# A change to a kernel

A Trainium2 kernel in raw Bass. Each change is traced through the code before it is run; then its result is given, and at the end why.

## The inputs

From the reference program:

~~~python
D_MODEL = 1024
BATCH = 1
SEQ = 128
DEPTH = 2
DEC_BATCH = 1
DEC_SEQ = 512
PAST_LEN = 128
GRID_W = 64
N_ATT_LAYERS = (DEPTH + 1) // 2
N_SSD_LAYERS = DEPTH // 2
EPS = 1e-6
MIX_W = D_MODEL
DA_HEADS = 4
DA_HD = 64
DA_QK_W = DA_HEADS * 2 * DA_HD
DA_V_W = DA_HEADS * 2 * DA_HD
POOL_W = MIX_W - DA_V_W
POOL_WINDOWS = (2, 4, 8, 16)
POOL_GROUPS = 4
POOL_GC = POOL_W // POOL_GROUPS
ATT_IN_W = 2 * DA_QK_W + DA_V_W + POOL_W
Q_BLOCK = 128
ROPE_THETA = 10000.0
ROPE_NF = DA_HD // 4
SSD_DI = 2 * D_MODEL
SSD_HEADDIM = 64
SSD_HEADS = SSD_DI // SSD_HEADDIM
SSD_GROUPS = 4
SSD_STATE = 128
SSD_CONV = 3
SSD_CHUNK = 128
SSD_XBC_W = SSD_DI + 2 * SSD_GROUPS * SSD_STATE
SSD_IN_W = SSD_DI + SSD_XBC_W + 2 * SSD_HEADS
D_FF = 2816
FFN_CONV = 3
kernel_name = "hybrid_diffusion_diffattn_pool_ssd_step"
~~~

The reference program's inputs, by name, type and shape:

~~~text
x_prompt: float32 [1, 128, 1024]
x_sample: float32 [1, 512, 1024]
cache_k: float32 [1, 1, 128, 4, 2, 64]
cache_v: float32 [1, 1, 128, 4, 128]
state_ssm_fwd: float32 [1, 1, 32, 64, 128]
state_ssm_bwd: float32 [1, 1, 32, 64, 128]
c: float32 [1, 1024]
c_ctx: float32 [1024]
ada_w: float32 [2, 1024, 6144]
ada_b: float32 [2, 6144]
norm_mix_g: float32 [2, 1024]
norm_ffn_g: float32 [2, 1024]
att_w_in: float32 [1, 1024, 2048]
att_lambda: float32 [1, 4, 64]
att_subln_g: float32 [1, 128]
pool_w: float32 [1, 4, 128, 128]
pool_scale: float32 [1, 512]
att_w_out: float32 [1, 1024, 1024]
ssd_w_in: float32 [1, 1024, 5184]
ssd_conv_w: float32 [1, 3, 3072]
ssd_conv_b: float32 [1, 3072]
ssd_dt_bias: float32 [1, 2, 32]
ssd_a_log: float32 [1, 2, 32]
ssd_d: float32 [1, 32]
ssd_norm_g: float32 [1, 2048]
ssd_w_out: float32 [1, 2048, 1024]
ffn_w_up: float32 [2, 1024, 5632]
ffn_conv_w: float32 [2, 3, 5632]
ffn_conv_b: float32 [2, 5632]
ffn_w_down: float32 [2, 2816, 1024]
final_norm_g: float32 [1024]
~~~

## The kernel

This version passes the check below. Parts that the changes do not touch are left out, as marked.

~~~python
import math
from contextlib import ExitStack
import numpy as np
import concourse.bass as bass
from concourse import mybir
F32 = mybir.dt.float32
F32R = mybir.dt.float32r
ALU = mybir.AluOpType
ACT = mybir.ActivationFunctionType
AXX = mybir.AxisListType.X
P = 128
D = 1024
# ... lines 13 to 19 left out
CHUNKS = 1 + NS // P
# ... lines 21 to 27 left out
GROUPS = 4
GH = 8
# ... lines 30 to 50 left out
PARAM_AT = {}
# ... lines 52 to 59 left out
    after = {}
# ... lines 61 to 65 left out
        for kind in ("rotq", "rotk", "trk"):
# ... lines 67 to 81 left out
    after[(15, 3)] = after.get((15, 3), []) + [("out", 0), ("out", 1)] + after.pop((16, 0)) + [("out", 2), ("pool", 3)]
# ... lines 83 to 94 left out
    for ev in schedule:
        if ev[0] in readers:
# ... lines 97 to 103 left out
def ssd_schedule():
    after = {}
# ... lines 106 to 110 left out
    for g in range(GROUPS):
# ... lines 112 to 120 left out
        for c in range(CHUNKS):
# ... lines 122 to 127 left out
            put(*slots[at - (0 if (g, c) == (GROUPS - 1, 1) else 2)], "seg", g, c)
            put(*slots[at + 2], "yd", g, c)
        put(*slots[10], "stT", g)
        if g == GROUPS - 1:
            for i, ks in ((6, (0, 1, 2, 3)), (10, (4, 5, 6)), (13, (7, 8, 9)), (16, (10, 11))):
                for k in ks:
                    put(*slots[i], "ynorm", g, k)
            for k, i in enumerate((9, 10, 11, 11, 13, 14, 14, 16, 17, 17, 19, 20)):
                put(*slots[i], "yout", g, k)
# ... lines 137 to 157 left out
class Steps:
    def __init__(self, eng, sem):
        self.eng, self.sem, self.n, self.off = eng, sem, 0, 0
# ... lines 161 to 163 left out
    def wait(self):
        self.eng.wait_ge(self.sem, self.off + self.n)
# ... lines 166 to 170 left out
def bc(ap, at, n):
    shape = list(ap.shape)
    return ap.unsqueeze(at).broadcast_to(shape[:at] + [n] + shape[at:])
def build(nc, A, O):
    with ExitStack() as ctx:
# ... lines 176 to 292 left out
        R = a("R", [P, 2, GH, P])
# ... lines 294 to 300 left out
        dt, acs, dec, wst, eacs = (a(n, [P, CHUNKS, 64]) for n in ("dt", "acs", "dec", "wst", "eacs"))
# ... lines 302 to 304 left out
        cbm = a("cbm", [P, 2, P])
# ... lines 306 to 313 left out
        R_mid = at("R_mid", [P, 2, GH, P], F32, aligned(g_at + 12 * W * 4))[0]
        R_last = at("R_last", [P, 2, GH, P], F32, aligned(h_at + 12 * W * 4))[0]
        N_MID, N_ALL = CHUNKS * (GROUPS - 1), CHUNKS * GROUPS
        def row_home(n):
            if n < N_MID:
                return (R, R_mid)[n % 2]
            return (R, R_last)[(n - N_MID) % 2]
        def row_before(n):
            return n - 1 if n == N_MID else n - 2
        def rows_in(n, d_):
            if n < N_MID:
                return (R_in, RM_in)[n % 2][d_], 16 * (n // 2 + 1)
            i = n - N_MID
            return (RL_in[d_], 16 * (i // 2 + 1)) if i % 2 else (R_in[d_], 16 * (-(-N_MID // 2) + i // 2 + 1))
# ... lines 328 to 356 left out
        def bank(b, n=512, o=0):
            return ps[:, 512 * b + o:512 * b + o + n]
        def sem(name):
            return ctx.enter_context(nc.semaphore(name))
# ... lines 361 to 382 left out
        memset_done = sem("memset_done")
        xt_ps = sem("xt_ps")
        xt_done = sem("xt_done")
        wdt_hi_done = sem("wdt_hi_done")
        lam_e = sem("lam_e")
        abc_done = sem("abc_done")
        lam_s = sem("lam_s")
        sv_moved = sem("sv_moved")
        ada_mm = sem("ada_mm")
        ada_rows = sem("ada_rows")
        ada_cols = sem("ada_cols")
        mod_done = sem("mod_done")
        sq_added = sem("sq_added")
        y_added = sem("y_added")
        sq_ready = sem("sq_ready")
        ss_done = sem("ss_done")
        ms_done = sem("ms_done")
        root_done = sem("root_done")
        diag_done = sem("diag_done")
        rb_done = sem("rb_done")
        t_done = sem("t_done")
        gain_done = sem("gain_done")
        shift_hi = sem("shift_hi")
        shift_lo = sem("shift_lo")
        raw_ready = sem("raw_ready")
        ffn_v = sem("ffn_v")
        h_hi_done = sem("h_hi_done")
        h_ready = sem("h_ready")
        att_mm = sem("att_mm")
        att_free_act = sem("att_free_act")
        att_free_dve = sem("att_free_dve")
        q_roped = sem("q_roped")
        k_roped = sem("k_roped")
        smax = sem("smax")
        att_a = sem("att_a")
        o_sqd = sem("o_sqd")
        o_root = sem("o_root")
        o_dg = sem("o_dg")
        o_hi = sem("o_hi")
        pool_y = sem("pool_y")
        pool_hi = sem("pool_hi")
        g_ready = sem("mix_ready")
        ffn_id = sem("ffn_id")
        ffn_silu = sem("ffn_silu")
        hm_done = sem("hm_done")
        ffn_hi = sem("ffn_hi")
        f_ready = sem("ffn_ready")
        dtT_mm = sem("dtT_mm")
        dtT_copied = sem("dtT_copied")
        dt_xb = sem("dt_xb")
        dt_exp = sem("dt_exp")
        da_done = sem("da_done")
        acs_done = sem("acs_done")
        tot_w = sem("tot_w")
        acs_exp = sem("acs_exp")
        ssd_mm = sem("ssd_mm")
        ssd_free_act = sem("ssd_free_act")
        ssd_free_dve = sem("ssd_free_dve")
        conv_id = sem("conv_id")
        conv_silu = sem("conv_silu")
        xw_done = sem("xw_done")
        st_done = sem("st_done")
        seg_exp = sem("seg_exp")
        W_done = sem("W_done")
        y_done = sem("y_done")
        yn_hi = sem("yn_hi")
        y_ready = sem("y_ready")
        y_sqd = sem("y_sqd")
        y_ss = sem("y_ss")
        yr_ms = sem("yr_ms")
        yr_root = sem("yr_root")
        yr_dg = sem("yr_dg")
        yr_rb = sem("yr_rb")
        rbs_done = sem("rbs_done")
        fin_ps = sem("fin_ps")
        fin_y = sem("fin_y")
        so_x = sem("so_x")
        da_read = sem("da_read")
        pmat_in = sem("pmat_in")
        y_stored = [sem("y_stored0"), sem("y_stored1")]
        block = ctx.enter_context(nc.Block())
        def pcol(name, i=0):
            return par[:, PARAM_AT[name] + i:PARAM_AT[name] + i + 1]
        def modc(layer, j, k, s):
            i = layer * 48 + j * 8 + k
            return mod[:, i, s:s + 1]
        def h_done(n, k):
            return h_ready, 8 * n + k + 1
        def rrow(n):
            return rbs if n else rrow_att
        def sums(n):
            return sums0[:, :] if n == 0 else sums_[:, :]
        def acc_free(a_):
            ends = acc_ends[a_]
            return (acc_free_act if ends[0] == "act" else acc_free_dve), ends[1]
        acc_ends, count = [], {"act": 0, "dve": 0}
        for a_ in range(A_F1 + FFN_TILES):
            who = "dve"
            if A_E <= a_ < A_O and (a_ - A_E) % 10 >= 6:
                who = "act"
            count[who] += 1
            acc_ends.append((who, count[who]))
        def dve_accs(a_):
            assert acc_ends[a_][0] == "dve"
            return acc_ends[a_][1]
        def y_squares(k):
            return y_sums[:, :] if k == 0 else (y_sq if k < 12 else y_sq_end)[k % 2][:, 0:W]
        def att_end(key):
            who, n = ATT_END[ATT_USE[key]]
            return (att_free_act if who == "act" else att_free_dve), n
        def ssd_end(key):
            who, n = SSD_END[SSD_USE[key]]
            return (ssd_free_act if who == "act" else ssd_free_dve), n
        def att_col(t):
            return (t % 3) * 512 + (t // 3) * P if t < 12 else 1536 + (t - 12) * P
        def ssd_tile(e):
            g, i = divmod(e, 10)
            return ("b", 16 + g) if i == 0 else ("c", 20 + g) if i == 1 else ("x", 4 * g + i - 2) if i < 6 else \
                ("z", 4 * g + i - 6)
        def ssd_col(e):
            kind, m = ssd_tile(e)
            return m * P if kind == "z" else DI + m * P
        kp = "(k p) m -> p k m"
        w_att = A["att_w_in"][0].rearrange(kp, p=P)
        w_ao = A["att_w_out"][0].rearrange(kp, p=P)
        w_ssd = A["ssd_w_in"][0].rearrange(kp, p=P)
# ... lines 509 to 524 left out
        def _(sp):
# ... lines 526 to 673 left out
            def row_loads(n, d_):
                g, c = divmod(n, CHUNKS)
                if n == N_MID + 1:
# ... lines 677 to 679 left out
                src = scr_acs[c, 32 * d_ + g * GH:32 * d_ + (g + 1) * GH, :]
                sp.dma_start(row_home(n)[:, d_, :, :], src.partition_broadcast(P)).then_inc(rows_in(n, d_)[0], 16)
            def state_loads(g):
                if g:
                    sp.wait_ge(ssd_mm, SSD_USE[("init", g - 1, 1)] + 1)
                for d_, name in enumerate(("state_ssm_fwd", "state_ssm_bwd")):
                    src = A[name][0, 0, g * GH:(g + 1) * GH].rearrange("(q r) p n -> (r p) q n", r=2)
                    sp.dma_start(st_in[:, d_, :, :], src).then_inc(st_in_dma, 16)
            def state_stores(g):
                for d_, name in enumerate(("new_state_fwd", "new_state_bwd")):
                    dst = O[name][0, 0, g * GH:(g + 1) * GH].rearrange("(q r) p n -> (r p) q n", r=2)
                    sp.wait_ge(*ssd_end(("stT", g, d_)))
                    sp.dma_start(dst, st_out[:, :, :]).then_inc(st_stored, 16)
            def beside(tile):
                for ev in SSD:
                    if SSD_TILE[ev] != tile:
                        continue
                    if ev[0] == "init" and ev[2] == 1 and ev[1] + 1 < GROUPS:
                        state_loads(ev[1] + 1)
                    if ev[0] == "yd":
                        n = CHUNKS * ev[1] + ev[2]
                        after = () if n == N_MID - 2 else (n + 1, n + 2) if n in (N_MID - 1, N_MID) else (n + 2,)
                        for i in after if n != N_MID - 1 else (n + 1,):
# ... lines 703 to 748 left out
        def _(pool):
            nc.gpsimd.memset(ones[:, :], 1.0).then_inc(ones_done, 1)
            def split(j, t, i, k):
# ... lines 752 to 762 left out
                for n_, (a_, b_) in enumerate(cuts):
                    pool.wait_ge(w_hi_done, 2 * t + (1 + n_))
                    ins = nc.gpsimd.tensor_tensor(w_lo[j % 2][:, a_:b_, :], raw[j][:, a_:b_, :],
                                                  w_hi[j % 2][:, a_:b_, :].bitcast(F32), ALU.subtract)
# ... lines 767 to 779 left out
        def _(pe):
# ... lines 781 to 889 left out
            for ev in ATT:
                kind = ev[0]
                if kind == "mm":
# ... lines 893 to 907 left out
                    continue
                if kind == "mix":
                    continue
                if kind == "out":
                    out_first(OUT_FIRST[2 * ev[1]:2 * ev[1] + 2])
                    continue
                if kind == "S":
# ... lines 915 to 929 left out
                    continue
                b = att_begin(ev)
                if kind == "ada":
                    ada_steps((8 + 2 * ev[1], 9 + 2 * ev[1]), b).then_inc(att_mm, 1)
                    continue
                if kind == "turn":
                    ada_turn(ev[1], b).then_inc(att_mm, 1)
                    continue
# ... lines 938 to 1053 left out
            def ssd_begin(key):
                u = SSD_USE[key]
                if u >= 4:
                    who, n = SSD_END[u - 4]
                    pe.wait_ge(ssd_free_act if who == "act" else ssd_free_dve, n)
                return 4 + u % 4
            for ev in SSD:
                kind = ev[0]
                if kind == "mm":
# ... lines 1063 to 1080 left out
                    continue
                if kind == "dtT":
# ... lines 1083 to 1087 left out
                    continue
                if kind == "sum":
# ... lines 1090 to 1098 left out
                    continue
                if kind == "acsT":
                    pe.wait_ge(acs_done, 1)
                    for i in range(2):
                        b = ssd_begin(ev + (i,))
                        for c in (range(4) if i == 0 else (4,)):
                            ins = tr(bank(b, P, P * (c % 4))[0:64, :], acs[:, c, :], ident)
                        ins.then_inc(ssd_mm, 1)
                    continue
                g = ev[1]
                if kind == "seg":
                    continue
                if kind == "yout":
# ... lines 1112 to 1148 left out
                elif kind == "yd":
                    b = ssd_begin(ev)
                    for d_ in range(2):
                        pe.wait_ge(W_done, 2 * (CHUNKS * g + ev[2]) + d_ + 1)
                        for r in range(GH):
                            half = HD * (r % 2)
                            ins = mm(bank(b, P, (r // 2) * P)[half:half + HD, :], xdt[:, d_, r * HD:(r + 1) * HD],
                                     row_home(CHUNKS * g + ev[2])[:, d_, r, :], start=d_ == 0 and r < 2, stop=False, skip_group_check=True)
# ... lines 1157 to 1215 left out
        def _(act):
            A_ = nc.scalar.activation
            step = Steps(act, act_step)
            SCALE = HD ** -0.5
# ... lines 1220 to 1241 left out
            def high(n, k):
                act.wait_ge(gain_done, n + 1)
                hi, _ = h_at_k(n, k)
                for s_, cols in SEGS:
                    ins = A_(hi[:, cols], xT[:, k, cols], ACT.Copy, scale=gain1[:, n, k, s_:s_ + 1])
# ... lines 1247 to 1258 left out
            A_(a_bc[:, :], a_bc[:, :], ACT.Exp).then_inc(abc_done, 1)
            act.wait_ge(lam_s, 1)
            A_(small[:, 18:20], small[:, 16:18], ACT.Exp).then_inc(lam_e, 1)
# ... lines 1262 to 1264 left out
            for ev in ATT:
                kind = ev[0]
                if kind == "mm":
                    _, t, q = ev
                    if q == 3 and t < 12:
# ... lines 1270 to 1272 left out
                        for s_, cols in SEGS:
                            ins = A_(buf[:, cols], buf[:, cols], ACT.Identity, bias=buf[:, NP_ + s_:NP_ + s_ + 1])
                        ins.then_inc(raw_ready, 1)
                    continue
# ... lines 1277 to 1289 left out
                elif kind == "S":
                    _, h, j = ev
                    n = 5 * h + j
                    for c in range(2):
# ... lines 1294 to 1299 left out
                        A_(prob[j % 2][:, c, 0:P if j == 0 else KEYS], src, ACT.Exp, bias=small[:, i:i + 1],
                           scale=SCALE, accum_out=small[:, i + 4:i + 5]).then_inc(att_free_act, 1)
# ... lines 1302 to 1357 left out
            def ffn(l, t0, a0):
                wc = PARAM_AT["ffn_conv_w"] + l * 132
                n_ = 2 * l + 1
                for p, (m0, n) in enumerate(PARTS):
                    tp, ap = t0 + 2 * m0 + 8 * p, a0 + 2 * m0 + 8 * p
                    f0 = FT * l + m0
                    def pair(i):
                        for half, buf in enumerate((cg, cv)):
# ... lines 1366 to 1374 left out
                            for s_, cols in ((0, slice(0, S0)), (1, slice(S0, W))):
                                b_ = 24 + 2 * half + s_
                                ins = A_(buf[:, cols], acc(half)[:, cols], ACT.Identity, bias=small[:, b_:b_ + 1],
                                         scale=param_at(m + (wc + 44)))
# ... lines 1379 to 1394 left out
                            down(i)
            ffn(0, T_F0, T_F0)
            root(2)
            for k in range(KD):
                act.wait_ge(t_done, k + 1)
                for s_, cols in SEGS:
                    ins = A_(h_hi[:, k, cols], tn[k % 2][:, cols], ACT.Identity, bias=modc(1, 0, k, s_))
                ins.then_inc(h_hi_done, 1)
            act.wait_ge(dtT_mm, 1)
            A_(dt_T[:, :], bank(6, W, 512 - HALF)[0:64, :], ACT.Copy).then_inc(dtT_copied, 1)
            act.wait_ge(x_spilled, 32)
            def ssd_wait(key):
                act.wait_ge(ssd_mm, SSD_USE[key] + 1)
                return 4 + SSD_USE[key] % 4
            def conv_row(name, i):
                return par[:, PARAM_AT[name] + i:PARAM_AT[name] + i + 1]
            def y_high(k):
                if k == 0:
                    act.wait_ge(mm_done, T_E + 40)
                act.wait_ge(*ssd_end(("yd", k // 4, 4)))
                A_(y_hi[:, k, :], yg[:, k, :], ACT.Copy, scale=pcol("ssd_norm_g", k)).then_inc(yn_hi, 1)
                if k >= 3:
                    act.wait_ge(y_added, k - 2)
                A_(y_squares(k), yg[:, k, :], ACT.Square).then_inc(y_sqd, 1)
            def conv_buf(e):
                g, i = divmod(e, 10)
                return bT[g % 2] if i == 0 else cT[g % 2] if i == 1 else cx
            for ev in SSD:
                kind = ev[0]
                if kind == "mm":
                    _, e, q = ev
                    if q == 0:
                        continue
                    what, m = ssd_tile(e)
                    g, i = divmod(e, 10)
                    act.wait_ge(mm_done, T_E + e + 1)
                    if what == "z":
                        if e == 36:
                            act.wait_ge(ssd_mm, SSD_USE[("yd", GROUPS - 2, 3)] + 1)
                        A_(yg[:, m, :], acc(e % 2), ACT.Silu).then_inc(acc_free_act, 1)
                        continue
                    if i < 2 and g >= 2:
                        act.wait_ge(*ssd_end(("yd", g - 2, 4)))
                    if i == 2 and g:
                        act.wait_ge(*ssd_end(("trx", g - 1, 3, 1)))
                    if i > 2:
                        act.wait_ge(*ssd_end(("trx", g, i - 3, 1)))
                    buf = conv_buf(e)
                    A_(buf[:, :], acc(e % 2), ACT.Identity, bias=conv_row("ssd_conv_b", m),
                       scale=conv_row("ssd_conv_w", 24 + m)).then_inc(conv_id, 1)
                    act.wait_ge(acc_free_dve, dve_accs(A_E + e))
                    A_(buf[:, :], buf[:, :], ACT.Silu).then_inc(conv_silu, 1)
                    continue
                g = ev[1]
                if kind == "ynorm":
                    y_high(ev[2])
                elif kind == "dtT":
                    act.wait_ge(dt_xb, 1)
                    step(A_(dt_e, dt_x, ACT.Abs))
                    step.wait()
# ... lines 1455 to 1461 stand in the diff
                        b = ssd_wait(ev + (i,))
                        A_(acsT[:, 512 * i:512 + 128 * i], bank(b, 512 - 384 * i)[0:64, :], ACT.Copy
                           ).then_inc(ssd_free_act, 1)
                elif kind in ("trB", "trx"):
                    for i in range(2):
                        b = ssd_wait(ev + (i,))
                        cs = slice(1, CHUNKS) if i == 0 else slice(0, 1)
                        dst = b_tok[g % 2][:, cs, :] if kind == "trB" else \
                            x_tok[g % 2][:, cs, ev[2] * P:(ev[2] + 1) * P]
                        if g >= 2 and i == 0 and (kind == "trB" or ev[2] == 0):
                            act.wait_ge(*ssd_end(("yd", g - 2, 4)))
                            act.wait_ge(st_done, CS_AT[("csf", g - 2, 3)] + 1)
                        A_(dst, bank(b, P * (4 if i == 0 else 1)).rearrange("p (c n) -> p c n", n=P), ACT.Copy
                           ).then_inc(ssd_free_act, 1)
                elif kind == "init":
                    d_ = ev[2]
                    b = ssd_wait(ev)
                    if g:
                        act.wait_ge(ssd_mm, SSD_USE[("yo", g - 1, 4, 1)] + 1)
                    A_(st_f[1][:, :] if d_ == 0 else st_b[:, 3, :], bank(b), ACT.Copy).then_inc(ssd_free_act, 1)
                elif kind == "seg":
                    n = 5 * g + ev[2]
                    c = ev[2]
                    for d_ in range(2):
                        act.wait_ge(*rows_in(n, d_))
# ... lines 1487 to 1496 stand in the diff
                        if g or d_:
                            act.wait_ge(st_stored, 16 * (2 * g + d_))
                        A_(st_out[:, :, :], bank(b).rearrange("p (q n) -> p q n", q=4), ACT.Copy
                           ).then_inc(ssd_free_act, 1)
            for k in range(12, 16):
                y_high(k)
            act.wait_ge(yr_ms, 1)
            A_(small[:, 8:13], small[:, 0:5], ACT.Sqrt).then_inc(yr_root, 1)
            act.wait_ge(x_back, 32)
            act.wait_ge(mod_done, ADA_LAST + 1)
            for hi, i, _, _, k0, k1 in H2_PADS:
                ins = A_(hi[:, i:i + k1 - k0, PADS], mod[:, 72 + k0:72 + k1, :], ACT.Copy)
            ins.then_inc(shift_hi, 1)
            for m in range(KD):
                square(3, m, (so_x, m + 1), sq[m % 2][:, :], before=m < 7)
                if m == 7:
                    A_(h_hi[:, 7, PADS], mod[:, 79, :], ACT.Copy).then_inc(shift_hi, 1)
            root(3)
            ffn(1, T_F1, A_F1)
            act.wait_ge(ms_done, 5)
            A_(small[:, 8:13], small[:, 0:5], ACT.Sqrt).then_inc(root_done, 1)
        @block.vector
        def _(dve):
            tt, ts, stt, cp = nc.vector.tensor_tensor, nc.vector.tensor_scalar, nc.vector.scalar_tensor_tensor, \
                nc.vector.tensor_copy
            step = Steps(dve, dve_step)
            RANGES = ((0, slice(0, NP_)), (1, slice(S0, S0 + NS)))
            f32 = lambda ap: ap.bitcast(F32)
            step(nc.vector.memset(xT[:, :, PADS], 0.0))
            step(nc.vector.memset(rrow_att[:, PADS], 1.0))
            nc.vector.memset(sv_in[:, :, :], 0.0).then_inc(memset_done, 1)
            dve.wait_ge(par_ps, 1)
            step(cp(par[:, 0:512], bank(4)))
            step.wait()
            cp(par[:, 512:N_PARAM], bank(5, N_PARAM - 512)).then_inc(par_done, 1)
            def ada_row_out(m):
                dve.wait_ge(ada_mm, ada_done(4 * m + 3))
                cp(ada_row_of(m)[:, 0:2 * P], bank(6, 2 * P)).then_inc(ada_rows, 1)
            def mod_out(m, b):
                i = 8 * ADA_J[m]
                dst = mod[:, i:i + 8, :].rearrange("p (q j) s -> p q j s", j=2)
                src = bank(b, 2 * P).rearrange("p (j q x) -> p q j x", j=2, q=4)[:, :, :, 0:2]
                bias = par[:, PARAM_AT["ada_b"] + i:PARAM_AT["ada_b"] + i + 8].rearrange("p (q j) -> p q j", j=2)
                return tt(dst, src, bc(bias, 3, 2), ALU.add)
            def mod_evac(m, b=6):
                dve.wait_ge(ada_cols, m + 1 - (3 if m >= 5 else 0))
                mod_out(m, b).then_inc(mod_done, 1)
            def gain(n, after):
                ks = slice(0, KD)
                dve.wait_ge(mod_done, after)
                l, j = n // 2, 1 + 3 * (n % 2)
                name = "norm_mix_g" if n % 2 == 0 else "norm_ffn_g"
                g0, c0 = PARAM_AT[name] + 8 * l, l * 48 + j * 8
                stt(gain1[:, n, ks, :], mod[:, c0 + ks.start:c0 + ks.stop, :], 1.0,
                    bc(par[:, g0 + ks.start:g0 + ks.stop], 2, 2), ALU.add, ALU.mult).then_inc(gain_done, 1)
            def inv_root(n):
                dve.wait_ge(ss_done, n + 1)
                ts(small[:, 0:5], bank(7, 5), 1.0 / D, EPS, ALU.mult, ALU.add).then_inc(ms_done, 1)
                dve.wait_ge(root_done, n + 1)
                step(nc.vector.reciprocal(small[:, 48:53], small[:, 8:13]))
                step.wait()
            def add_square(n, m, buf):
# ... lines 1559 to 1561 left out
                tt(sums(n), sums(n), buf[:, :], ALU.add).then_inc(sq_added, 1)
            def low(n, k):
# ... lines 1564 to 1566 left out
                for s_, cols in RANGES:
                    ins = stt(lo[:, cols], xT[:, k, cols], gain1[:, n, k, s_:s_ + 1], f32(hi[:, cols]), ALU.mult,
                              ALU.subtract)
                    (step(ins) if s_ == 0 else ins.then_inc(h_ready, 1))
            def shift_low(n):
# ... lines 1572 to 1574 left out
                tt(h_lo[:, :, PADS], mod[:, i:i + 8, :], f32(h_hi[:, :, PADS]), ALU.subtract).then_inc(shift_lo, 1)
            def root_row(n):
                inv_root(n)
                tt(diag[:, :, :], bc(ident, 1, CHUNKS), bc(small[:, 48:53], 2, P), ALU.mult).then_inc(diag_done, 1)
            def row(n):
# ... lines 1580 to 1582 left out
                for s_, cols in RANGES:
                    step(cp(rrow(n)[:, cols], bank(4, P) if s_ == 0 else bank(5)))
                step.wait()
            def scale(slot, n):
                step(tt(acc(slot), acc(slot), rrow(n)[:, :], ALU.mult))
                step.wait()
            def side_pads(slot):
                step(cp(acc_wide(slot)[:, 0:W + 2:W + 1], acc(slot)[:, PADS]))
# ... lines 1591 to 1605 left out
            step.wait()
            step(nc.vector.tensor_reduce(small[:, 16:17], lam_in[:, 0, :], AXX, ALU.add))
            nc.vector.tensor_reduce(small[:, 17:18], lam_in[:, 2, :], AXX, ALU.add).then_inc(lam_s, 1)
            dve.wait_ge(wdt_hi_done, 1)
            step(tt(wdt_lo[:, :, :], wdt[:, :, :], f32(wdt_hi[:, :, :]), ALU.subtract))
            step(ts(small[:, 22:23], pcol("att_subln_g"), 1.0 - LAM_INIT, None, ALU.mult))
            dve.wait_ge(abc_done, 1)
            step(ts(a_bc[:, :], a_bc[:, :], -1.0, None, ALU.mult))
            dve.wait_ge(lam_e, 1)
            step(tt(small[:, 20:21], small[:, 19:20], small[:, 18:19], ALU.subtract))
            step.wait()
            step(ts(small[:, 21:22], small[:, 20:21], -LAM_INIT, None, ALU.add))
            step.wait()
            def att_zeros():
# ... lines 1620 to 1625 left out
                step.wait()
# ... lines 1627 to 1630 left out
            for ev in ATT:
                kind = ev[0]
                if kind == "mm":
                    _, t, q = ev
                    if q != 3:
                        continue
# ... lines 1637 to 1650 left out
                    else:
                        g = t - 12
                        dve.wait_ge(mm_done, t + 1)
                        if g:
                            step.wait()
# ... lines 1656 to 1660 left out
                        for d_ in range(g + 1):
# ... lines 1662 to 1666 left out
                            step(tt(dst[:, nlo:nhi], s_[:, nlo + a0_:nhi + a0_], s_[:, nlo + b0_:nhi + b0_], ALU.add))
                            step.wait()
# ... lines 1669 to 1674 left out
                        step.wait()
                        step(tt(pooled[:, 0:NP_], pooled[:, 0:NP_], pb[0][:, 8:8 + NP_], ALU.subtract))
                        tt(pooled[:, S0:S0 + NS], pooled[:, S0:S0 + NS], pb[0][:, 152:152 + NS], ALU.subtract
                           ).then_inc(pool_y, 1)
                        dve.wait_ge(pool_y, g + 1)
                    continue
                if kind == "ada":
                    b = att_wait(ev)
                    m, part = divmod(ev[1] + 4, 2)
                    if part == 0:
                        cp(ada_row_of(m)[:, :], bank(b, 2 * P)).then_inc(att_free_dve, 1)
                    else:
                        dve.wait_ge(*att_end(("ada", ev[1] - 1)))
                        tt(ada_row_of(m)[:, :], ada_row_of(m)[:, :], bank(b, 2 * P), ALU.add).then_inc(att_free_dve, 1)
                        dve.wait_ge(*att_end(ev))
                        nc.vector.memset(small[:, 60:61], 0.0).then_inc(ada_rows, 1)
                    continue
                if kind == "turn":
# ... lines 1693 to 1696 left out
                    continue
                if kind in ("rotq", "rotk"):
# ... lines 1699 to 1704 left out
                    step.wait()
                    tt(rtmp, bank(b), rope[:, 1, :], ALU.mult).then_inc(att_free_dve, 1)
                    step(tt(sam, sam, rope[:, 0, :], ALU.mult))
                    if kind == "rotq":
                        step(cp(qz[0:64, 0, 0:P], src[0:64, 0:P]))
                        step(cp(qz[64:128, 1, 0:P], src[64:128, 0:P]))
                        step.wait()
                        step(tt(qz[0:64, 0, P:], sam[0:64, :], rtmp[0:64, :], ALU.add))
                        step(tt(qz[64:128, 1, P:], sam[64:128, :], rtmp[64:128, :], ALU.add))
                        step.wait()
                        nc.vector.memset(small[:, 62:63], 0.0).then_inc(q_roped, 1)
                    else:
                        dve.wait_ge(att_mm, ATT_USE[("trk", h)] + 1)
                        step(cp(kT[:, 0:P], src[:, 0:P]))
                        step.wait()
                        step(tt(kT[:, P:P + NS], sam, rtmp, ALU.add))
                        step.wait()
                        nc.vector.memset(small[:, 61:62], 0.0).then_inc(k_roped, 1)
                elif kind == "S":
                    _, h, j = ev
                    for c in range(2):
# ... lines 1726 to 1729 left out
                        step.wait()
                        ts(small[:, i:i + 1], small[:, 54 + c:55 + c], -HD ** -0.5, None, ALU.mult
                           ).then_inc(smax, 1)
                elif kind == "mix":
# ... lines 1734 to 1738 left out
                    step.wait()
# ... lines 1740 to 1742 left out
                    step(ts(att[j % 2][:, 0:n], prob[j % 2][:, 0, 0:n], small[:, 56:57], None, ALU.mult))
                    step.wait()
                    stt(att[j % 2][:, 0:n], prob[j % 2][:, 1, 0:n], small[:, 58:59], att[j % 2][:, 0:n], ALU.mult,
                        ALU.add).then_inc(att_a, 1)
                    dve.wait_ge(att_a, 5 * h + j + 1)
                    t_before[j % 2] = ATT_USE[("T", h, j)]
                elif kind == "ssO":
                    h = ev[1]
                    b = att_wait(ev)
                    ts(small[:, 32:37], bank(b, 5), 1.0 / P, EPS, ALU.mult, ALU.add).then_inc(att_free_dve, 1)
                    dve.wait_ge(o_root, h + 1)
                    step(nc.vector.reciprocal(small[:, 45:50], small[:, 40:45]))
                    step.wait()
                    if h:
                        dve.wait_ge(att_mm, ATT_USE[("rbO", h - 1)] + 1)
                    tt(o_diag[:, :, :], bc(ident, 1, CHUNKS), bc(small[:, 45:50], 2, P), ALU.mult
                       ).then_inc(o_dg, 1)
                elif kind == "rbO":
# ... lines 1761 to 1764 left out
                    for s_, cols in RANGES:
                        rbp = bank(b, P) if s_ == 0 else bank(b + 1)
                        ins = stt(o_nrm[:, cols], o_sb[:, cols], small[:, 22:23], rbp, ALU.mult, ALU.mult)
                        (step(ins) if s_ == 0 else ins.then_inc(att_free_dve, 1))
                    dve.wait_ge(o_hi, h + 1)
                    tt(g_lo[:, h, :], o_nrm[:, :], f32(g_hi[:, h, :]), ALU.subtract).then_inc(g_ready, 1)
                elif kind == "pool":
# ... lines 1772 to 1775 left out
                    ts(pmul[:, :], bank(b, W, 512 - HALF), pcol("pool_scale", g), None, ALU.mult
                       ).then_inc(att_free_dve, 1)
                    dve.wait_ge(pool_hi, g + 1)
                    tt(g_lo[:, 4 + g, :], pmul[:, :], f32(g_hi[:, 4 + g, :]), ALU.subtract).then_inc(g_ready, 1)
            def col(t_, m):
                return t_[:, m, :] if isinstance(m, int) else t_[:, bass.ds(m, 1), :]
            def residual(l, j, m, slot):
                for s_, cols in RANGES:
# ... lines 1784 to 1788 left out
                    ins = stt(x_, acc(slot)[:, cols], gate, x_, ALU.mult, ALU.add)
# ... lines 1790 to 1804 left out
            def ffn(l, t0, a0):
# ... lines 1806 to 1809 left out
                step(stt(nws[:, :], par[:, wc:wc + 44], -1.0, par[:, wc + 44:wc + 88], ALU.mult, ALU.subtract))
                step.wait()
                step(tt(nws[:, :], nws[:, :], par[:, wc + 88:wc + 132], ALU.subtract))
                root_row(n_)
                for p, (m0, n) in enumerate(PARTS):
# ... lines 1815 to 1820 left out
                    def pair(i):
                        for half, buf in enumerate((cg, cv)):
# ... lines 1823 to 1826 left out
                            scale(half, n_)
                            side_pads(half)
                            nw = nws[:, m:m + 1] if isinstance(m, int) else nws[:, bass.ds(m, 1)]
                            ts(small[:, 24 + 2 * half:26 + 2 * half], acc(half)[:, PADS], nw, pcol_at(m + bc_), ALU.mult,
                               ALU.add).then_inc(ffn_v, 1)
                            dve.wait_ge(ffn_id, 2 * i + (2 * f0 + half + 1))
                            src = acc_wide(half)
                            step(stt(buf[:, :], src[:, 0:W], pcol_at(m + wc), buf[:, :], ALU.mult, ALU.add))
                            step.wait()
                            stt(buf[:, :], src[:, 2:W + 2], pcol_at(m + (wc + 88)), buf[:, :], ALU.mult,
                                ALU.add).then_inc(acc_free_dve, 1)
# ... lines 1838 to 1845 left out
                        tt(col(g_lo, i), hm[:, :], f32(col(g_hi, i)), ALU.subtract).then_inc(f_ready, 1)
# ... lines 1847 to 1880 left out
            def low_2(k):
                dve.wait_ge(h_hi_done, 16 + k + 1)
                for s_, cols in RANGES:
                    ins = stt(h_lo[:, k, cols], tn[k % 2][:, cols], modc(1, 0, k, s_), f32(h_hi[:, k, cols]),
                              ALU.add, ALU.subtract)
                    (step(ins) if s_ == 0 else ins.then_inc(h_ready, 1))
            for k in range(KD):
                if k >= 2:
                    dve.wait_ge(*h_done(2, k - 2))
                for s_, cols in RANGES:
                    rbp = bank(4, P) if s_ == 0 else bank(5)
                    ins = stt(tn[k % 2][:, cols], xT[:, k, cols], gain1[:, 2, k, s_:s_ + 1], rbp, ALU.mult, ALU.mult)
# ... lines 1893 to 1899 left out
            c64 = lambda ap: ap.rearrange("p (c x) -> p c x", c=CHUNKS)
            def chain(ins):
                step(ins)
                step.wait()
            def series(powers):
                for k in powers:
                    chain(tt(dt_p, dt_p, dt_z, ALU.mult))
                    chain(ts(dt_p, dt_p, 1.0 / k, None, ALU.add))
            def time_steps(e):
                if e == 0:
                    dve.wait_ge(dt_exp, 1)
                    chain(ts(dt_s, dt_e, 2.0, None, ALU.add))
# ... lines 1912 to 1914 left out
                    chain(ts(dt_p, dt_z, 1.0 / 17, 1.0 / 15, ALU.mult, ALU.add))
                elif e == 1:
                    series((13, 11, 9, 7))
                elif e == 2:
                    series((5, 3, 1))
                    chain(stt(dt_p, dt_p, 2.0, dt_s, ALU.mult, ALU.mult))
                    chain(stt(dt[:, :, :], c64(dt_x), 0.0, c64(dt_p), ALU.max, ALU.add))
                    tt(da3, dt[:, :, :], bc(a_bc[:, :], 1, CHUNKS), ALU.mult).then_inc(da_done, 1)
            def ssd_wait(key):
                dve.wait_ge(ssd_mm, SSD_USE[key] + 1)
                return 4 + SSD_USE[key] % 4
            def per_head(t_, c, d_, g):
                return bc(t_[:, c, 32 * d_ + GH * g:32 * d_ + GH * (g + 1)], 2, HD)
            h64 = lambda ap: ap.rearrange("p (r x) -> p r x", x=HD)
            def y_low(k):
                dve.wait_ge(yn_hi, k + 1)
                dve.wait_ge(y_sqd, k + 1)
                stt(y_lo[:, k, :], yg[:, k, :], pcol("ssd_norm_g", k), f32(y_hi[:, k, :]), ALU.mult, ALU.subtract
                    ).then_inc(y_ready, 1)
                if k:
                    if k > 1:
                        dve.wait_ge(y_added, k - 1)
                    tt(y_sums[:, :], y_sums[:, :], y_squares(k), ALU.add).then_inc(y_added, 1)
            def weigh(ev):
                kind, g, c = ev
                i = CS_AT[ev]
                if i >= 2:
                    dve.wait_ge(ssd_mm, SSD_USE[CS_LIST[i - 2]] + 1)
                tt(h64(xw[i % 2][:, :]), h64(x_tok[g % 2][:, c, :]), per_head(wst, c, 0 if kind == "csf" else 1, g),
                   ALU.mult).then_inc(xw_done, 1)
            def skip_term(g, c):
                if c >= 2:
                    dve.wait_ge(ssd_mm, SSD_USE[("yd", g, c - 2)] + 1)
                elif g:
                    dve.wait_ge(ssd_mm, SSD_USE[("yd", g - 1, 4)] + 1)
                return tt(h64(y1[c % 2][:, :]), h64(x_tok[g % 2][:, c, :]), bc(d_bc[:, GH * g:GH * (g + 1)], 2, HD),
                          ALU.mult)
            n_id = 0
            for ev in SSD:
                kind = ev[0]
                if kind == "mm":
                    _, e, q = ev
                    what, m = ssd_tile(e)
                    if q == 0:
                        continue
                    g, i = divmod(e, 10)
                    if what == "z":
                        continue
                    buf = bT[g % 2] if i == 0 else cT[g % 2] if i == 1 else cx
                    n_id += 1
                    dve.wait_ge(conv_id, n_id)
                    src = acc(e % 2)
                    at_w = PARAM_AT["ssd_conv_w"] + m
                    chain(stt(buf[:, 1:W], src[:, 0:W - 1], par[:, at_w:at_w + 1], buf[:, 1:W], ALU.mult, ALU.add))
                    stt(buf[:, 0:W - 1], src[:, 1:W], par[:, at_w + 48:at_w + 49], buf[:, 0:W - 1], ALU.mult, ALU.add
                        ).then_inc(acc_free_dve, 1)
                    if e in (1, 2):
                        time_steps(e)
                    continue
                if kind == "dtT":
                    b = ssd_wait(ev)
                    tt(c64(dt_x), c64(bank(b, 320)), bc(dtb_bc[:, :], 1, CHUNKS), ALU.add).then_inc(ssd_free_dve, 1)
                    dve.wait_ge(*ssd_end(ev))
                    nc.vector.memset(small[:, 60:61], 0.0).then_inc(dt_xb, 1)
                    time_steps(0)
# ... lines 1980 to 1990 stand in the diff
                    dve.wait_ge(acs_exp, 1)
                    tt(wst[:, :, :], wst[:, :, :], dt[:, :, :], ALU.mult).then_inc(da_read, 1)
                    dve.wait_ge(da_read, 1)
                    continue
                if kind == "ynorm":
                    y_low(ev[2])
                if kind in ("ynorm", "yout", "seg"):
                    continue
                g = ev[1]
                c = ev[2] if len(ev) > 2 else 0
                xt = x_tok[g % 2][:, c, :]
                if kind == "init" and c == 0:
                    dve.wait_ge(*ssd_end(("trx", g, 3, 1)))
                    weigh(("csb", g, 4))
                elif kind in ("csb", "csf"):
                    if kind == "csb" and c == 4:
                        dve.wait_ge(*ssd_end(("init", g, 1)))
                    d_ = 0 if kind == "csf" else 1
                    if CS_LIST.index(ev) + 1 < len(CS_LIST):
                        after = CS_LIST[CS_LIST.index(ev) + 1]
                        if after[1] == g:
                            weigh(after)
                    b = ssd_wait(ev)
                    if c == 0:
                        if g:
                            dve.wait_ge(ssd_mm, SSD_USE[("stT", g - 1, 1)] + 1)
                        cp(st_p[:, d_, :], bank(b)).then_inc(ssd_free_dve, 1)
                        dve.wait_ge(*ssd_end(ev))
                        nc.vector.memset(small[:, 60:61], 0.0).then_inc(st_done, 1)
                    else:
                        old = st_f[c % 2][:, :] if d_ == 0 else st_b[:, c - 1, :]
                        new = st_f[(c + 1) % 2][:, :] if d_ == 0 else st_b[:, c - 2, :]
                        chain(tt(h64(st_tmp[:, :]), h64(old), per_head(dec, c, d_, g), ALU.mult))
                        tt(new, st_tmp[:, :], bank(b), ALU.add).then_inc(ssd_free_dve, 1)
                        dve.wait_ge(*ssd_end(ev))
                        nc.vector.memset(small[:, 60:61], 0.0).then_inc(st_done, 1)
                elif kind == "cb":
                    n = 5 * g + c
                    b = ssd_wait(ev)
                    if n:
                        dve.wait_ge(W_done, 2 * n)
                    tt(cbm[:, :, :], bc(bank(b, P), 1, 2), masks, ALU.mult).then_inc(ssd_free_dve, 1)
                    if c == 0:
                        skip_term(g, 0).then_inc(y_done, 1)
                    if n:
                        dve.wait_ge(R_used, 2 * n)
                    else:
                        dve.wait_ge(acs_stored, 16)
                    for d_ in range(2):
                        step(tt(h64(xdt[:, d_, :]), h64(xt), per_head(dt, c, d_, g), ALU.mult))
                    dve.wait_ge(*ssd_end(ev))
                    step.wait()
# ... lines 2043 to 2049 stand in the diff
                        dve.wait_ge(acc_free_act, acc_ends[A_E + 10 * g + 9][1])
                    dst = yg[:, 4 * g:4 * g + 4, chunk_col(c):chunk_col(c) + P]
                    tt(dst, bank(b).rearrange("p (q n) -> p q n", q=4), dst, ALU.mult).then_inc(ssd_free_dve, 1)
                elif kind == "yo":
                    y_ = y1[c % 2][:, :]
                    chain(skip_term(g, c))
                    for d_ in range(2):
                        b = ssd_wait(ev + (d_,))
                        tt(h64(y2[:, :]), h64(bank(b)), per_head(eacs, c, d_, g), ALU.mult).then_inc(ssd_free_dve, 1)
                        dve.wait_ge(*ssd_end(ev + (d_,)))
                        ins = tt(y_, y_, y2[:, :], ALU.add)
                        if d_ == 0:
                            chain(ins)
                        else:
                            ins.then_inc(y_done, 1)
                            dve.wait_ge(y_done, 5 * g + c + 1)
            for k in range(12, 16):
                y_low(k)
            dve.wait_ge(y_ss, 1)
            ts(small[:, 0:5], bank(6, 5), 1.0 / DI, EPS, ALU.mult, ALU.add).then_inc(yr_ms, 1)
            dve.wait_ge(yr_root, 1)
            chain(nc.vector.reciprocal(small[:, 48:53], small[:, 8:13]))
            tt(diag[:, :, :], bc(ident, 1, CHUNKS), bc(small[:, 48:53], 2, P), ALU.mult).then_inc(yr_dg, 1)
            dve.wait_ge(yr_rb, 1)
            step(cp(rbs[:, 0:NP_], bank(6, P)))
            step(cp(rbs[:, S0:S0 + NS], bank(7)))
            step.wait()
            nc.vector.memset(small[:, 60:61], 0.0).then_inc(rbs_done, 1)
            dve.wait_ge(x_back, 32)
            dve.wait_ge(shift_hi, 3)
            for hi, i, lo, j, k0, k1 in H2_PADS:
                ins = tt(lo[:, j:j + k1 - k0, PADS], mod[:, 72 + k0:72 + k1, :], f32(hi[:, i:i + k1 - k0, PADS]),
                         ALU.subtract)
                (step(ins) if k1 < 7 else ins.then_inc(shift_lo, 1))
            for m in range(KD):
                dve.wait_ge(mm_done, so_done(m))
                buf = tn[m % 2]
                for s_, cols in RANGES:
                    ins = stt(buf[:, cols], acc(so_slot(m))[:, cols], modc(1, 2, m, s_), rbs[:, cols], ALU.mult, ALU.mult)
                    (step(ins) if s_ == 0 else ins.then_inc(acc_free_dve, 1))
                dve.wait_ge(acc_free_dve, dve_accs(A_O) + m)
                for s_, cols in RANGES:
                    ins = tt(xT[:, m, cols], xT[:, m, cols], buf[:, cols], ALU.add)
                    (step(ins) if s_ == 0 else ins.then_inc(so_x, 1))
                dve.wait_ge(so_x, m + 1)
                if m:
                    low(3, m - 1)
                if m >= 2:
                    add_square(3, m - 1, sq[(m - 1) % 2])
            add_square(3, 7, sq[1])
            low(3, 7)
            dve.wait_ge(shift_hi, 4)
            tt(h_lo[:, 7, PADS], mod[:, 79, :], f32(h_hi[:, 7, PADS]), ALU.subtract).then_inc(shift_lo, 1)
            ffn(1, T_F1, A_F1)
            inv_root(4)
            dve.wait_ge(fg_in, 16)
            for c in range(CHUNKS):
                dve.wait_ge(fin_ps, c + 1)
                if c >= 2:
                    dve.wait_ge(y_stored[c % 2], 16 * (c // 2))
                src = bank(4, D) if c % 2 == 0 else bank(2, D)
                stt(y_out[c % 2][:, :], src, small[:, 48 + c:49 + c], fg_bc[:, :], ALU.mult, ALU.mult
# ... lines 2112 to 2156 left out
~~~

## The check

Each version is built for the chip and then run in the instruction-level simulator with its race detector on. The run must end, and the outputs must be finite and agree with the reference within bounds. A version can fail by a data race, a semaphore race, a deadlock, NaN or inf, wrong values, a read of memory that it has not written, or a refusal by the build. The simulator fills memory that was never written with NaN and refuses most reads of bytes that still belong to an earlier tile.

## Change 1, to the kernel above

~~~diff
--- before.py
+++ after.py
@@ -1455,7 +1455,7 @@
                     A_(dt_e, dt_e, ACT.Exp, scale=-1.0).then_inc(dt_exp, 1)
                 elif kind == "acsT":
                     act.wait_ge(tot_w, 1)
-                    A_(eacs[:, :, :], acs[:, :, :], ACT.Exp)
+                    A_(eacs[:, :, :], acs[:, :, :], ACT.Exp, scale=-1.0)
                     A_(dec[:, :, :], dec[:, :, :], ACT.Exp)
                     A_(wst[:, :, :], wst[:, :, :], ACT.Exp).then_inc(acs_exp, 1)
                     for i in range(2):
@@ -1487,10 +1487,8 @@
                         R_ = row_home(n)
                         for r in range(GH):
                             i = 32 * d_ + GH * g + r
-                            ins = A_(R_[:, d_, r, :], R_[:, d_, r, :], ACT.Relu, bias=acs[:, c, i:i + 1], scale=-1.0)
-                        step(ins)
-                        step.wait()
-                        A_(R_[:, d_, :, :], R_[:, d_, :, :], ACT.Exp, scale=-1.0).then_inc(seg_exp, 1)
+                            ins = A_(R_[:, d_, r, :], R_[:, d_, r, :], ACT.Exp, bias=acs[:, c, i:i + 1], scale=-1.0)
+                        ins.then_inc(seg_exp, 1)
                 elif kind == "stT":
                     for d_ in range(2):
                         b = ssd_wait(ev + (d_,))
@@ -1980,11 +1978,11 @@
                     continue
                 if kind == "sum":
                     b = ssd_wait(ev + (0,))
-                    cp(acs[:, :, :], c64(bank(b, 320))).then_inc(ssd_free_dve, 1)
+                    ts(acs[:, :, :], c64(bank(b, 320)), -1.0, None, ALU.mult).then_inc(ssd_free_dve, 1)
                     b = ssd_wait(ev + (1,))
                     cp(dec[:, :, :], c64(bank(b, 320))).then_inc(ssd_free_dve, 1)
                     dve.wait_ge(*ssd_end(ev + (1,)))
-                    tt(wst[:, :, :], dec[:, :, :], acs[:, :, :], ALU.subtract).then_inc(tot_w, 1)
+                    tt(wst[:, :, :], dec[:, :, :], acs[:, :, :], ALU.add).then_inc(tot_w, 1)
                     nc.vector.memset(small[:, 60:61], 0.0).then_inc(acs_done, 1)
                     continue
                 if kind == "acsT":
@@ -2043,7 +2041,8 @@
                     for d_ in range(2):
                         dve.wait_ge(seg_exp, 2 * n + d_ + 1)
                         R_ = row_home(n)
-                        tt(R_[:, d_, :, :], R_[:, d_, :, :], bc(cbm[:, d_, :], 1, GH), ALU.mult).then_inc(W_done, 1)
+                        stt(R_[:, d_, :, :], R_[:, d_, :, :], 1.0, bc(cbm[:, d_, :], 1, GH), ALU.min, ALU.mult
+                            ).then_inc(W_done, 1)
                 elif kind == "yd":
                     b = ssd_wait(ev)
                     if c == 0:
~~~

### Trace

**Step 1. The diff in order.**
- Hunk 1, ACT "acsT": the `eacs` exponential gains `scale=-1.0`. It touches `eacs` and `acs`.
- Hunk 2, ACT "seg": eight Relu activations, a step wait and one wide Exp become eight Exp activations, the last with `seg_exp`. It touches `R_[:, d_, r, :]` and `acs[:, c, i:i+1]`.
- Hunk 3, DVE "sum": the copy of bank(b, 320) into `acs` becomes a multiply by -1.0, and `wst` becomes `dec + acs`.
- Hunk 4, DVE "cb": `tt` mult becomes `stt` with min 1.0, then mult by `cbm`, still in place in `R_` and still with `W_done`.

**Step 2. Is the sign flip carried to every printed reader of acs?** Write a for the old value, so the tile now holds -a.
- `eacs`: exp(-1.0 · (-a)) = exp(a), as before.
- `wst`: dec + (-a) = dec - a, as before. Its Exp and its multiply by `dt` are untouched.
- PE "acsT": `tr(..., acs[:, c, :], ident)` turns -a, and ACT copies it to `acsT`. `src = scr_acs[c, 32 * d_ + g * GH:...]` is then broadcast into `row_home(n)`. The spill from `acsT` to `scr_acs` is in left-out lines. `R_[p, d_, r, l]` therefore starts as -a_l.
- "seg" bias: `acs[:, c, i:i + 1]` is -a_s.

No other printed line reads `acs`. `dec` comes from its own bank and keeps its sign.

**Step 3. Is the segment weight the same function?** The old code formed relu(-a_l + a_s), then exp of its negative: exp(min(a_l - a_s, 0)). The new Exp argument is -1.0 · (-a_l) + (-a_s) = a_l - a_s. The Trainium skill's ScalarE page gives func(scale · in + bias), so scale and bias fall as written. DVE then forms min(exp(a_l - a_s), 1.0). Since exp is monotone and exp(0) = 1, this equals exp(min(a_l - a_s, 0)). On the diagonal both give 1.

Index check: for n = 0 (g 0, c 0), d_ 0, r 0, i = 0 and the row is scr_acs[0, 0]. For n = 7 (g 1, c 2), d_ 1, r 3, i = 32 + 8 + 3 = 43 and the slice starts at 40, whose row 3 is 43. For n = 19 (g 3, c 4), d_ 1, r 7, i = 63 and the slice is 56:64, whose row 7 is 63. The signs and indices agree.

**Step 4. Does dropping the clamp before Exp allow overflow?** On the masked side, a_l - a_s is positive and can be as large as a chunk's summed decay over 128 tokens. fp32 exp overflows near 88. Whether a reaches that depends on the drawn A_log and dt bias, which are left out. If it does, ACT writes +inf in masked places. The `stt` applies `ALU.min` with 1.0 first, giving 1.0, and only then multiplies by `cbm`. So inf · 0 is never formed, and PE reads `row_home(...)` only after `W_done`. No NaN arises, and what reaches the matmuls is finite. The remaining exposure is a check that rejects an inf in an intermediate tile; the printed lines do not settle whether inf occurs. This stays as a risk, not a finding.

**Step 5. Does one seg_exp on the last of eight activations cover all eight?** DVE waits `seg_exp, 2 * n + d_ + 1`: 1 and 2 for n = 0, 15 and 16 for n = 7, 39 and 40 for n = 19. ACT gives one increment per d_, so the counts are unchanged. The skill's PSUM page calls the ScalarE queue strict FIFO, with engine-attached updates firing at completion. The eighth activation comes behind the seven others on that queue. The eight write disjoint r slices, each in place in a single instruction, so the old Relu-to-Exp dependency through `R_` is gone, and with it the need for `step.wait()`. `Steps.n` counts only what is passed to it, so the ACT wait after Abs follows the same local count. Whether another engine waits on `act_step` is not shown.

**Step 6. Are the inputs of "seg" ready?** `act.wait_ge(*rows_in(n, d_))` stands before the activations and covers the row DMA. Those rows descend from `acsT`, which descends from PE after `pe.wait_ge(acs_done, 1)`. The bias tile was also ordered for ACT by `act.wait_ge(tot_w, 1)`: `tot_w` is raised by the `wst` instruction, which itself follows `dve.wait_ge(*ssd_end(ev + (1,)))`. The end count of ("sum", 1) lies after the increment on the `acs` instruction on the same semaphore and engine. Both `acs` and `dec` are therefore complete before the add reads them.

**Step 7. Are the new operands legal?** `ts(acs, bank, -1.0, None, ALU.mult)` has one PSUM tensor input and writes fp32 SBUF; the form with None also stands in `ts(a_bc[:, :], a_bc[:, :], -1.0, None, ALU.mult)`. `acs` is [128, 5, 64] and c64 of 320 columns is [128, 5, 64]. The `stt` takes `R_` [128, 8, 128], immediate 1.0 and `cbm` broadcast to [128, 8, 128], all SBUF. Neither slice cuts the partition dimension, so both tiles keep their full 128 partitions and share a start quadrant. The output overlaps in0 exactly, element on element, and two tensor inputs leave no 2-port mode. The VectorE page's hazard does not arise.

**Step 8. Do the neighbours of the altered DVE instruction still hold?** `W_done` still gets one increment per d_, matching PE's `2 * (CHUNKS * g + ev[2]) + d_ + 1`. The next "cb" overwrites `cbm` after `dve.wait_ge(W_done, 2 * n)`, which counts the `stt` reads. Before its first `stt`, `dve.wait_ge(*ssd_end(ev))` orders `cbm`. No wait was lost here.

**Step 9. Weighing.** The algebra closes at every printed reader, the `seg_exp` and `W_done` counts are unchanged, and the removed wait guarded a dependency that no longer exists. The riskiest new access is the DVE read of all eight `R_` slices, closed by `dve.wait_ge(seg_exp, 2 * n + d_ + 1)` against the last in-order activation. The one open doubt is an inf from the unclamped Exp in masked places, which `ALU.min` turns into 1.0 before the mask. The forecast is a pass, with an intermediate inf as the likeliest way to be wrong.

Verdict before the run: it passes the check (chance of passing: 70 in 100).

### Result

The version produced NaN or inf.

~~~text
NonfiniteError: dt.float32@R_158_set+1280:[[2048, 128], [1, 128]]_acted has 1407 nonfinite elements, 8.587646484375%
~~~

## Trying a fix

Step 4 named this exposure. The message reports 1407 nonfinite values in one 128 by 128 activation output of `R`; offset 1280 is `d_` 1, `r` 2. `ALU.min` acts too late. A repair must bound the row before Exp, keeping the single ACT pass.

~~~diff
--- before.py
+++ after.py
@@ -444,4 +444,5 @@
         st_done = sem("st_done")
         seg_exp = sem("seg_exp")
+        rows_clamped = sem("rows_clamped")
         W_done = sem("W_done")
         y_done = sem("y_done")
@@ -1485,4 +1486,5 @@
                     for d_ in range(2):
                         act.wait_ge(*rows_in(n, d_))
+                        act.wait_ge(rows_clamped, 2 * n + d_ + 1)
                         R_ = row_home(n)
                         for r in range(GH):
@@ -1948,4 +1950,18 @@
                 return tt(h64(y1[c % 2][:, :]), h64(x_tok[g % 2][:, c, :]), bc(d_bc[:, GH * g:GH * (g + 1)], 2, HD),
                           ALU.mult)
+            rows_at = [0, 0, 0]
+            def clamp_rows(upto):
+                while rows_at[0] < upto:
+                    n = rows_at[0]
+                    rows_at[0] += 1
+                    for d_ in range(2):
+                        i = 32 * d_ + GH * (n // CHUNKS)
+                        R_ = row_home(n)[:, d_, :, :]
+                        dve.wait_ge(*rows_in(n, d_))
+                        tt(R_, R_, bc(acs[:, n % CHUNKS, i:i + GH], 2, P), ALU.max).then_inc(rows_clamped, 1)
+            def clamp_ready():
+                while rows_at[0] < rows_at[1] and \
+                        rows_at[0] - (1 if rows_at[0] in (N_MID, N_MID + 1) else 2) < rows_at[2]:
+                    clamp_rows(rows_at[0] + 1)
             n_id = 0
             for ev in SSD:
@@ -1993,4 +2009,7 @@
                 if kind == "ynorm":
                     y_low(ev[2])
+                if kind == "seg":
+                    rows_at[1] = CHUNKS * ev[1] + ev[2] + 1
+                    clamp_ready()
                 if kind in ("ynorm", "yout", "seg"):
                     continue
@@ -2040,4 +2059,5 @@
                     step.wait()
                     for d_ in range(2):
+                        clamp_rows(n + 1)
                         dve.wait_ge(seg_exp, 2 * n + d_ + 1)
                         R_ = row_home(n)
@@ -2046,4 +2066,6 @@
                 elif kind == "yd":
                     b = ssd_wait(ev)
+                    rows_at[2] = CHUNKS * g + c + 1
+                    clamp_ready()
                     if c == 0:
                         dve.wait_ge(acc_free_act, acc_ends[A_E + 10 * g + 9][1])
~~~

With rows -a_l and bias -a_s, DVE forms max(-a_l, -a_s), so the Exp argument is min(a_l, a_s) - a_s, never positive. `rows_clamped` orders DVE before ACT, and row reuse stays behind `W_done` and PE. The new risk is a deadlock: DVE now waits for row loads whose schedule is partly left out. Clamping waits for the `yd` that triggers the load, with "cb" as fallback, which makes a cycle unlikely. One semaphore is added. Chance of passing: 77 in 100.

The patched version passed the check.

The run confirms that bounding the row before Exp removes the nonfinite output; the patched version was not run on a chip. The patch cures the fault. DVE makes an added pass over each row block and ACT's Exp waits for it. `ALU.min` with 1.0 is now redundant. No run tested the "cb" fallback alone. Another place is ACT itself: a Relu before Exp, at the price of the second activation.

## Why change 1 failed

The check lists "NaN or inf" as a failure and applies it to what an activation writes, not only to the outputs. Before the change, Relu kept the argument of Exp at most 0 and its result at most 1, in the masked places too. On a chip, not run, `min` then mult would likely give the same weights, since inf becomes 1 before the mask.

The trace in hindsight. Step 4 reached the place and left it. It wrote "If it does, ACT writes +inf in masked places", then closed with "This stays as a risk, not a finding", weighing what reaches the matmuls as the likelier test. The printed check names inf as a failure, so a later clamp could not be relied on.

The magnitude was named there, a chunk's summed decay against 88, but not estimated. `acs` holds sums over a chunk of 128 positions, and with the Relu gone nothing bounded the masked side. A mean decay of about 0.7 per position across the chunk already passes 88.

The verdict then put 70 on a pass although step 9 named this as the likeliest error. The sign and index findings of steps 2 and 3 hold, and the patched version, which passed, rests on them.

To carry over. When a clamp is moved from before an Exp to after it, show that the Exp's argument stays below the overflow point near 88 over the masked elements too, or keep a clamp before the Exp, because this check rejects an inf in an intermediate tile even where a later min would hide it.
